# A change to a kernel

A Trainium2 kernel in raw Bass. Each change is traced through the code before it is run; then its result is given, and at the end why.

## The inputs

From the reference program:

~~~python
D_MODEL = 1024
BATCH = 1
SEQ = 512
DEPTH = 1
N_META = 16
D_MIX = D_MODEL
GLA_HEADS = 4
GLA_DK = D_MIX // 4 // GLA_HEADS
GLA_DV = D_MIX // 2 // GLA_HEADS
GLA_RANK = 16
GLA_TAU = 16.0
GLA_CHUNK = 64
GLA_PAD = GLA_CHUNK - N_META
SWA_HEADS = 8
SWA_KV_HEADS = 2
SWA_GROUP = SWA_HEADS // SWA_KV_HEADS
SWA_HD = D_MIX // 2 // SWA_HEADS
SWA_WINDOW = 128
SWA_BLOCK = 128
ROPE_DIM = SWA_HD // 4
ROPE_THETA = 500000.0
D_FF = 4 * D_MODEL
EPS = 1e-5
IN_SIZES = (GLA_HEADS * GLA_DK,
            GLA_HEADS * GLA_DK,
            GLA_HEADS * GLA_DV,
            GLA_HEADS * GLA_DV,
            GLA_RANK,
            SWA_HEADS * SWA_HD,
            SWA_KV_HEADS * SWA_HD,
            SWA_KV_HEADS * SWA_HD)
D_IN = sum(IN_SIZES)
CHUNK = 64
Q_BLOCK = 128
EPS_2 = 1e-6
DA_HEADS = 8
DA_HEAD_DIM = 64
DA_WIDTH = DA_HEADS * 2 * DA_HEAD_DIM
ROPE_THETA_2 = 10000.0
ML_HEADS = 4
ML_WIDTH = D_MODEL
ML_HEAD_DIM = ML_WIDTH // ML_HEADS
CONV_WIDTH = 4
D_FF_2 = 2816
def setup_inputs(seed=0):
    out = dict(first_inputs(seed))
    for name, value in second_inputs(seed + 1).items():
        if name != "x":
            out[name + "_2"] = value
    return out
def setup_inputs(seed=0):
    import zlib
    import numpy as np
    out = dict(_drawn_inputs(seed))
    spreads = {}
    factors = {'norm_mix_w': 2.874,
     'gla_norm_w': 5.855,
     'sinks': 64.0,
     'norm_ff_w': 3.049,
     'lambda_q1_2': 23.524,
     'lambda_k1_2': 64.0,
     'lambda_q2_2': 4.304,
     'lambda_k2_2': 2.802,
     'g_subln_2': 4.623,
     'conv_b_2': 8.0,
     'ml_skip_2': 8.0,
     'g_mlnorm_2': 7.05,
     'g_ff2_2': 3.032}
    for name, (base, spread) in spreads.items():
        noise = np.random.default_rng([zlib.crc32(name.encode()), seed]).standard_normal(out[name].shape)
        drawn = base * np.exp(spread * noise) if base else spread * noise
        out[name] = __import__('jax').numpy.asarray(drawn.astype(out[name].dtype))
    for name, factor in factors.items():
        out[name] = (out[name] * factor).astype(out[name].dtype)
    return out
~~~

## The kernel

This version passes the check below. Parts that the changes do not touch are left out, as marked.

~~~python
from contextlib import ExitStack
import numpy as np
import concourse.bass as bass
from concourse import mybir
F32 = mybir.dt.float32
F32R = mybir.dt.float32r
I32 = mybir.dt.int32
ALU = mybir.AluOpType
ACT = mybir.ActivationFunctionType
AX = mybir.AxisListType
P = 128
T = 512
META = 16
D = 1024
KT = D // P
NB = T // P
NEG = -1.0e30
GH, GDK, GDV, RANK = 4, 64, 128, 16
# ... lines 19 to 25 left out
MH, MHD = 4, 256
# ... lines 27 to 30 left out
STAGES, SPLITS, AHEAD = 3, 4, 3
SQ0 = 1552
IN1 = ([("lr", 1536)] + [("gk", 256 + P * j) for j in range(2)] + [("gq", P * j) for j in range(2)] + [("sk", 2064), ("sv", 2192)]
       + [("sq", SQ0 + 64 * j) for j in range(4)] + [("gr", 1024)] + [("gv", 512 + P * j) for j in range(4)]
       + [("gr", 1024 + P * j) for j in range(1, 4)])
# ... lines 36 to 42 stand in the diff
SIDE = [("ga", 5 * D + P * j) for j in range(8)] + [("gb", 6 * D + P * j) for j in range(8)] + \
       [("op", 4 * D + P * j) for j in range(8)] + [("xm", 3 * D + P * j) for j in range(8)]
C_IN1 = 0
C_OUT1 = C_IN1 + len(IN1)
# ... lines 47 to 58 left out
assert (C_IN1 + 12) % 2 == 0 and (C_IN2 + 15) % 2 == 0 and SPLITS % 2 == 0
# ... lines 60 to 97 left out
def build(nc, t, out):
    ctx = ExitStack()
    with ctx:
        def sb(name, shape, dt=F32):
            return ctx.enter_context(nc.sbuf_tensor(name, shape, dt))
        def sem(name):
            return ctx.enter_context(nc.semaphore(name))
        bank = [ctx.enter_context(nc.psum_tensor(f"bank{b}", [P, T], F32)) for b in range(8)]
        stage = sb("stage", [P, STAGES, 1024])
        whi = sb("whi", [P, SPLITS, 1024], F32R)
        wlo = sb("wlo", [P, SPLITS, 1024], F32R)
# ... lines 109 to 116 stand in the diff
        arena = sb("arena", [P, TILES * T])
        def tl(k, n=1):
            return arena[:, k * T:(k + n) * T]
        def tiles(k, n):
            return tl(k, n).rearrange("p (a t) -> p a t", a=n)
        ident = sb("ident", [P, P])
        ones = sb("ones", [P, P])
        rows4 = sb("rows4", [MH, MH, P])
        par = sb("par", [P, 196])
# ... lines 126 to 132 stand in the diff
            at += int(np.prod(t[name].shape)) // P
        assert at == 196 and pcol["b_ada_2"] == 124
        def pc(name, k=0):
            return par[:, pcol[name] + k:pcol[name] + k + 1]
# ... lines 137 to 141 left out
        sinks = sb("sinks_b", [P, SH])
        eps = sb("eps", [P, 2])
        inv_d_gain = sb("inv_d_gain", [P, 9])
        inv_d, gain23 = inv_d_gain[:, 0:1], inv_d_gain[:, 1:9]
        b_if = sb("b_if_c", [8, 1])
        wgu = sb("wgu", [RANK, 256])
        wif = sb("wif", [P, 24, 8])
        landed = [sem(f"landed{s}") for s in range(STAGES)]
        chunk_hi, chunk_lo, chunk_done = sem("chunk_hi"), sem("chunk_lo"), sem("chunk_done")
# ... lines 151 to 154 left out
        S = {}
        def s(name):
            if name not in S:
                S[name] = sem(name)
            return S[name]
# ... lines 160 to 166 left out
        def cols(w, c0, n=P):
            return w[:, c0:c0 + n].rearrange("(k p) n -> p k n", p=P)
        def source(c):
            if c < C_OUT1:
                name, c0 = IN1[c]
                if name == "sq":
                    return [(cols(t["w_in"][0], c0, 64), (0, 64)), (cols(t["w_in"][0], c0 + 256, 64), (64, 128))]
                return [(cols(t["w_in"][0], c0), (0, P))]
            if c < C_FF1:
                w, n0 = t["w_out"][0], (c - C_OUT1) * P
                half = D // 2
# ... lines 178 to 224 left out
        gq, gk = tiles(0, 2), tiles(2, 2)
        gr = tiles(6, 4)
        gv = tl(10, 4).rearrange("p (b v) -> p b v", b=NB)
        sqk = tiles(14, 5)
        sv = tl(19).rearrange("p (b v) -> p b v", b=NB)
        levels = tl(22, 2).bitcast(I32).rearrange("p (l i) -> p l i", l=8)
        window = tl(24)[:, 0:272]
        tabs = sb("tabs", [P, 2, META + T])
# ... lines 233 to 236 left out
        kdT = tl(35, 2).rearrange("p (c k) -> p c k", c=NB)
        on = [tl(41), tl(42)]
        state = tl(0, 4).rearrange("p (c j v) -> p c j v", c=NB, j=2)
# ... lines 240 to 254 stand in the diff
        rot = tiles(26, 5)
        SW = [tl(k, 5)[:, 0:2176].rearrange("p (u k) -> p u k", u=8) for k in (0, 35)]
        PT = tl(5, 6).rearrange("p (u q) -> p u q", u=6)
# ... lines 258 to 282 left out
        after = sb("after", [P, P])
# ... lines 284 to 286 left out
        l4 = lrT[0:MH, 0:T]
# ... lines 288 to 313 left out
        def _(sp):
# ... lines 315 to 317 left out
            def load(c):
# ... lines 319 to 321 left out
                for src, at in parts:
                    dst = stage[:, c % STAGES, :].rearrange("p (k n) -> p k n", k=src.shape[1] if at is None else KT)
                    if at is not None:
                        dst = dst[at[0], at[1], :] if C_OUT1 <= c < C_FF1 else dst[:, :, at[0]:at[1]]
                    sp.dma_start(dst, src).then_inc(landed[c % STAGES], 16)
            def load_ffn(c0, i, static, steps):
                for j, src in enumerate(steps):
                    c = c0 + j
                    sp.wait_ge(chunk_lo, c - STAGES + 1)
                    dst = stage[:, (static + j) % STAGES, :]
                    if src.shape[-1] == P:
                        dst = dst.rearrange("p (k n) -> p k n", k=KT)
                    sp.dma_start(dst, src).then_inc(landed[(static + j) % STAGES], 16)
# ... lines 335 to 377 left out
        def _(act):
            link = Link(act, s("act_link"))
            A_ = nc.scalar.activation
            def hi(c, static=None):
                static = c if static is None else static
                if isinstance(c, int):
                    if c >= CHUNKS:
                        return
                    if c >= SPLITS:
                        act.wait_ge(chunk_done, c - SPLITS + 1)
                else:
                    i, per, base = c
                    act.wait_ge(chunk_done, i * per + (base - SPLITS + 1))
                wait_landed(act, c, static)
                A_(whi[:, static % SPLITS, :], stage[:, static % STAGES, :], ACT.Copy).then_inc(chunk_hi, 1)
            act.dma_start(ident[:, :], t["c_ident"]).then_inc(s("ident_loaded"), 16)
            def split_hi(n, kt, src, shift=0.0):
                if n > 0 and kt == 0:
                    act.wait_ge(chunk_done, split_last[n - 1] + 1)
# ... lines 397 to 401 left out
            def square(k, kt):
                act.wait_ge(H_added, norm_H[k] + kt + 1)
                dst = sq[kt % 2]
                if k in SUMMED:
                    if kt == 0:
                        dst = sq_sum
# ... lines 408 to 411 left out
                A_(dst, H[:, kt, :], ACT.Square).then_inc(s("sq_ready"), 1)
# ... lines 413 to 416 left out
            def norm(k, first=0):
# ... lines 418 to 431 left out
                for kt in range(KT):
                    act.wait_ge(s("u_ready"), 8 * split_seq[k] + kt + 1)
                    m = {3: 0, 4: 3, 5: 6}.get(k)
                    split_hi(split_no[k], kt, u0[kt % 4], 0.0 if m is None else mods[:, 8 * m + kt:8 * m + kt + 1])
# ... lines 436 to 444 left out
            for kt in range(5, KT):
                act.wait_ge(s("xt_done"), kt + 1)
                A_(H[:, kt, :], bank[kt % 4][:, :], ACT.Copy).then_inc(s("start_copied"), 1)
            act.wait_ge(s("xt_out"), PAR_OUT)
            for kt in range(KT):
                act.wait_ge(s("xt_done"), turned_at(kt))
# ... lines 451 to 458 stand in the diff
            def level_decay(lv):
                act.wait_ge(s("diff_ready"), lv + 1)
                d = DE[lv % 2]
                A_(d, d, ACT.Exp, scale=1 / 16.0).then_inc(s("decay_ready"), 1)
            def place(n):
# ... lines 464 to 466 left out
                for k0 in range(0, P, 2 * w):
                    for par_ in range(2):
                        for cp in range(2):
                            src = bank[4 + 2 * par_ + cp][:, :].rearrange("p (c h i) -> p c h i", c=2, h=2)
                            ins = A_(AT[k0:k0 + w, 2 * cp:2 * cp + 2, par_::2, k0 + w:k0 + 2 * w],
                                     src[k0:k0 + w, :, :, k0 + w:k0 + 2 * w], ACT.Copy)
                ins.then_inc(s("selected"), 1)
            def soft_gate():
                act.wait_ge(s("z_ready"), 1)
                for j in range(2):
                    A_(T1[:, j, :], bank[5 + j][:, :], ACT.Abs, bias=pc("b_gate", j))
                    link(A_(e1m[:, j, :], bank[7][:, j * META:(j + 1) * META], ACT.Abs, bias=pc("b_gate", j)))
                A_(T1, T1, ACT.Exp, scale=-1.0)
                link(A_(e1m, e1m, ACT.Exp, scale=-1.0))
                A_(T1, T1, ACT.Ln, bias=1.0)
                A_(e1m, e1m, ACT.Ln, bias=1.0).then_inc(s("softplus"), 1)
            def fetch_rotated():
                act.wait_ge(s("rot_zero"), 1)
                act.wait_ge(s("in1_out"), in1_slot(10) + 1)
                act.wait_ge(s("lv_done"), len(LEVELS) + 1)
                for hb in (0, 64):
                    for x, y in ((0, 8), (8, 0)):
                        act.dma_start(rot[hb + x:hb + x + 8, :, :], sqk[hb + y:hb + y + 8, :, :]).then_inc(s("rot_in"), 16)
                        act.dma_start(skmrot[hb + x:hb + x + 8, :], skm[hb + y:hb + y + 8, :]).then_inc(s("rot_in"), 16)
# ... lines 491 to 495 left out
                A_(e1m, e1m, ACT.Exp, scale=1 / 16.0)
                A_(decay, gg[:, :, META + P - 1::P], ACT.Exp, scale=1 / 16.0).then_inc(s("kdecay_ready"), 1)
            def take_turned():
# ... lines 499 to 507 stand in the diff
                    for h in range(GH):
# ... lines 509 to 515 stand in the diff
                    key_decays()
                if c == 14:
# ... lines 518 to 523 stand in the diff
                    level_decay(c - 5)
                if 7 <= c < 7 + PLACED:
# ... lines 526 to 547 stand in the diff
                    ins = A_(lrT[:, META:], b[0:RANK, :], ACT.Copy)
                elif name == "gq":
                    ins = A_(gq[:, j, :], b, ACT.Copy, scale=GDK ** -0.5)
                elif name == "gv":
                    for x in range(2):
                        ins = A_(gv[:, 2 * x:2 * x + 2, (j - 1) * P:(j + 1) * P],
                                 bank[(sl - 1 + x) % 3][:, :].rearrange("p (b v) -> p b v", b=2), ACT.Copy)
                        if x == 0:
                            ins.then_inc(s("in1_out"), 1)
                elif name == "sk":
                    ins = A_(sqk[:, 4, :], b, ACT.Copy)
                elif name == "sv":
                    ins = A_(tl(25), b, ACT.Copy)
                elif name == "sq":
                    ins = A_(sqk[:, j, :], b, ACT.Copy, scale=SHD ** -0.5)
# ... lines 563 to 573 stand in the diff
            act.wait_ge(s("ovar"), 1)
            A_(rsg, ssg, ACT.Sqrt).then_inc(s("ostd"), 1)
            def sw_exp(b):
                m = b % 2
# ... lines 578 to 582 left out
                A_(rs[m], rs[m], ACT.Copy).then_inc(s("sw_exp"), 1)
            sw_exp(0)
            sw_exp(1)
            for b in range(NB):
                if b:
                    act.wait_ge(s("sw_o"), b)
                for n, (g, kb) in enumerate(turns(b)):
                    act.wait_ge(s("sw_pt"), turned[b] + n + 1)
                    src, dst = bank[4 + (turned[b] + n) % 2], PT[:, 3 * g + kb, :]
                    if kb < 2:
                        ins = A_(dst, src[:, :], ACT.Copy)
                    else:
                        ins = A_(dst[0:META, :], src[0:META, :], ACT.Copy)
# ... lines 596 to 606 left out
            def ffn1_group(g, chunk, last=False):
                hi(*chunk(0))
                for j in range(2):
                    act.wait_ge(chunk_done, 4 * g + (C_FF1 + j + 1))
# ... lines 611 to 617 left out
            def ffn2_group(g, base, hid0, chunk, last=False):
                hi(*chunk(0))
                for j in range(2):
                    act.wait_ge(chunk_done, 6 * g + (base + 2 * j + 1))
# ... lines 622 to 624 left out
                    A_(hidhi[:, j, :], hid_t[j], ACT.Copy).then_inc(hid_rounded, 1)
# ... lines 626 to 661 left out
            for n, (name, c0) in enumerate(IN2):
# ... lines 663 to 668 left out
                act.wait_ge(chunk_done, c + 1)
# ... lines 670 to 682 left out
            def store_side(n, b):
# ... lines 684 to 687 left out
                A_(outst[n % 2], b, ACT.Copy).then_inc(s("side_out"), 1)
# ... lines 689 to 701 left out
            for i in range(UNITS + 1):
                if i < UNITS:
                    b, h = divmod(i, AH)
                    N = (b + 1) * P
# ... lines 706 to 714 left out
                if i < UNITS:
                    act.wait_ge(chunk_done, C_SIDE + i + 1)
# ... lines 717 to 720 left out
                    A_(amT[i % 2][:, 0:b + 1, :], bank[4][:, 0:N].rearrange("p (b q) -> p b q", q=P), ACT.Copy).then_inc(s("amt_out"), 1)
# ... lines 722 to 730 left out
            for m in range(3):
# ... lines 732 to 735 left out
                for pair in range(2):
                    c = C_QKV + 2 * m + pair
                    hi(c + AHEAD)
                    for q in range(4):
                        if q < 3:
                            act.wait_ge(s("qkv_done"), 3 * (c - C_QKV) + q + 1)
                        else:
                            act.wait_ge(chunk_done, c + 1)
                        A_((Ct, B, Dt)[m][:, 4 * pair + q, :], bank[q][:, :], ACT.Copy).then_inc(s("qkv_out"), 1)
# ... lines 745 to 760 left out
            for i in range(8):
# ... lines 762 to 766 left out
                A_(heads, bank[i % 4][:, :].rearrange("p (h v) -> p h v", h=2), ACT.Copy).then_inc(s("vt_out"), 1)
            def pa_evac(n):
                hi(C_PA + n + AHEAD)
                act.wait_ge(chunk_done, C_PA + n + 1)
                if n:
                    act.wait_ge(s("pa_spilled"), 16 * n)
                A_(pa_st, bank[pa_bank[n]][:, :], ACT.Copy).then_inc(s("pa_out"), 1)
# ... lines 774 to 778 left out
            def weights(h):
                for J in range(NB):
# ... lines 781 to 784 left out
                    N = T - J * P
                    A_(Wb[i % 2][:, 0:N], bank[i % 2][:, 0:N], ACT.Exp, bias=cT[:, 4 * J + h:4 * J + h + 1]).then_inc(s("wb_ready"), 1)
# ... lines 787 to 789 left out
            for h in range(MH):
# ... lines 791 to 796 left out
                A_(ssm[:, 4:5], ssm[:, 0:1], ACT.Copy).then_inc(s("mss"), 1)
# ... lines 798 to 840 left out
        def _(pe):
            mm = nc.tensor.matmul
            def three(out, sh, sl, mh, ml, start, stop, **kw):
                mm(out, sh, mh, start=start, stop=False, **kw)
                mm(out, sh, ml, start=False, stop=False, **kw)
                return mm(out, sl, mh, start=False, stop=stop, **kw)
            def w(st, kt, n=P):
                return (whi[:, st % SPLITS, kt * n:(kt + 1) * n], wlo[:, st % SPLITS, kt * n:(kt + 1) * n])
# ... lines 849 to 858 left out
            def project_two(c, outs, filling, lag):
                wait_split(c)
                for step in range(KT + lag):
                    for n, kt in ((0, step), (1, step - lag)):
# ... lines 863 to 869 left out
                        if kt == KT - 1:
                            ins.then_inc(chunk_done, 1)
# ... lines 872 to 879 left out
            def norm(k, free):
                for semaphore, value in free:
                    pe.wait_ge(semaphore, value)
                if k in SUMMED:
                    pe.wait_ge(s("sq_summed"), 5 * SUMMED[k] + 5)
                    mm(bank[7][:, :], ones[:, :], sq_sum, start=True, stop=False).then_inc(s("sq_used"), 1)
                    if k == 2:
                        pe.wait_ge(s("sqg_summed"), 5)
                        mm(bank[6][:, :], ones[:, :], sqg_sum, start=True, stop=False).then_inc(s("sqg_used"), 1)
                    for m in range(2):
                        pe.wait_ge(s("sq_ready"), 8 * IDX[k] + 7 + m)
                        mm(bank[7][:, :], ones[:, :], sq[m], start=False, stop=(m == 1)).then_inc(s("sq_used"), 1)
                        if k == 2:
                            pe.wait_ge(s("sqg_ready"), 7 + m)
                            mm(bank[6][:, :], ones[:, :], sqg[m], start=False, stop=(m == 1)).then_inc(s("sqg_used"), 1)
# ... lines 895 to 897 left out
            for kt in range(KT):
                if kt >= 4:
                    pe.wait_ge(s("xt_out"), kt - 3)
                for b in range(NB):
                    ins = nc.tensor.transpose(bank[kt % 4][:, b * P:(b + 1) * P], xrow[b][:, kt * P:(kt + 1) * P], ident[:, :])
                ins.then_inc(s("xt_done"), 1)
            pe.wait_ge(s("par_loaded"), 16 * len(PARAMS))
            nc.tensor.transpose(bank[7][:, 0:124], tl(10)[0:124, 0:P], ident[0:124, 0:124])
            nc.tensor.transpose(bank[7][:, 124:196], tl(11)[0:72, 0:P], ident[0:72, 0:72]).then_inc(s("xt_done"), 1)
            def turn_rows(kt):
                for b in range(NB):
                    ins = nc.tensor.transpose(bank[4 + kt % 4][:, b * P:(b + 1) * P], xnorm[b][:, kt * P:(kt + 1) * P], ident[:, :])
# ... lines 910 to 915 left out
            for kt in range(KT):
                ins = nc.tensor.transpose(bank[3][:, kt * META:(kt + 1) * META], mnorm[:, kt * P:(kt + 1) * P], ident[0:META, 0:META])
            ins.then_inc(s("xt_done"), 1)
            def project_turning(c, out):
                wait_split(c)
                for kt in range(KT):
                    pe.wait_ge(x_ready, kt + 1)
                    if kt + 4 < KT:
                        turn_rows(kt + 4)
                    ins = three(out, *w(c, kt), xhi[:, kt, :], xlo[:, kt, :], kt == 0, kt == KT - 1)
                return ins
# ... lines 927 to 937 stand in the diff
                    pe.wait_ge(s("in1_out"), 5)
                    pe.wait_ge(s("g_ready"), 1)
                else:
# ... lines 941 to 943 left out
                for c in range(NB):
                    for h in range(GH):
                        r0, j, t0 = 64 * (h % 2), h // 2, c * P
                        col = ((c % 2) * 2 + j) * P
                        ins = mm(bank[4 + 2 * (h % 2) + c // 2][:, col:col + P], k[r0:r0 + 64, j, t0:t0 + P],
                                 q[r0:r0 + 64, j, t0:t0 + P], start=True, stop=True)
                ins.then_inc(s("lv_done"), 1)
            def turn_keys():
                pe.wait_ge(s("kd_made"), 1)
                pe.wait_ge(s("selected"), 8)
                for c in range(NB):
                    for j in range(2):
# ... lines 956 to 970 stand in the diff
                ins.then_inc(s("st_done"), 1)
            def linear_out():
                pe.wait_ge(s("st_ready"), 1)
                for c in range(NB):
                    for j in range(2):
                        mm(bank[4 + c][:, j * 256:(j + 1) * 256], T1[:, j, c * P:(c + 1) * P], state[:, c, j, :],
                           start=(j == 0), stop=False, skip_group_check=True)
                    for h in range(GH):
# ... lines 979 to 985 stand in the diff
                if paired and c % 2:
                    continue
                if sl + paired >= 3:
                    pe.wait_ge(s("in1_out"), sl + paired - 2)
                if paired:
# ... lines 991 to 1007 stand in the diff
                        ins = nc.tensor.transpose(bank[(sl + 1) % 3][:, b * P:(b + 1) * P], tl(25)[:, b * P:(b + 1) * P], ident[:, :])
                    ins.then_inc(s("sv_t"), 1)
                if c == 1:
# ... lines 1011 to 1019 left out
            def sw_scores(b):
                for n, h in enumerate(HEADS):
# ... lines 1022 to 1027 left out
                    mm(out[:, k0:272], q, keys_w[r0:r0 + 64, at + k0:at + 272], start=True, stop=True).then_inc(s("sw_s"), 1)
            def out_turn(c):
                pe.wait_ge(s("on_ready"), c + 1)
                for h in range(GH):
                    ins = nc.tensor.transpose(bank[4 + c][:, h * P:(h + 1) * P], on[c % 2][:, h * P:(h + 1) * P], ident[:, :])
                ins.then_inc(s("ot_done"), 1)
            pe.wait_ge(s("rope_done"), 2)
            pe.wait_ge(s("in1_out"), in1_slot(len(IN1) - 1) + 1)
# ... lines 1036 to 1063 left out
            for c in range(C_OUT1, C_FF1):
# ... lines 1065 to 1067 left out
                project(c, bank[n % 4][:, :], filling=1 if n == 0 else None).then_inc(chunk_done, 1)
            def ffn_group(g, base, per, hb, hid0, first, filling=None, static=None, before_down=None):
                n1 = per - 2
                c0, st = (g * per + base), static
                if first:
                    project_two(c0, [bank[0][:, :], bank[1][:, :]], filling, 2 if n1 == 2 else 0)
                for j in range(2 if first else 0, n1):
                    if not first:
                        pe.wait_ge(H_added, g * 8 + (hb - 8 + 4 + j + 1))
                    project(c0 + j, bank[j][:, :], static=st + j).then_inc(chunk_done, 1)
                def down(j, x):
                    ins = three(bank[(4 + x) % 8][:, :], *w(st + n1 + j, x), hidhi[:, j, :], hidlo[:, j, :], j == 0, j == 1)
                    if x == KT - 1:
                        ins.then_inc(chunk_done, 1)
# ... lines 1082 to 1085 left out
                for j in range(2):
                    pe.wait_ge(hid_ready, g * 2 + (hid0 + j + 1))
                    wait_split(c0 + n1 + j)
# ... lines 1089 to 1118 left out
            for n, (name, _) in enumerate(IN2):
# ... lines 1120 to 1126 left out
                if n >= 4:
                    pe.wait_ge(s("in2_out"), n - 3 + (name in PAIRED))
                if name in PAIRED:
                    project_pair(c, [bank[n % 4], bank[(n + 1) % 4]]).then_inc(chunk_done, 2)
                else:
                    project(c, out).then_inc(chunk_done, 1)
# ... lines 1133 to 1173 left out
            for i in range(UNITS + 1):
                if i < UNITS:
                    if i:
                        pe.wait_ge(s("side_out"), i)
                    project(C_SIDE + i, bank[6][:, :]).then_inc(chunk_done, 1)
# ... lines 1179 to 1192 left out
            for k in range(6):
# ... lines 1194 to 1196 left out
                for q in range(4):
# ... lines 1198 to 1200 left out
                    for kt in range(2):
                        if k % 4 == 0 or m == 0 or m == 2:
                            pe.wait_ge(x_ready, 8 * (5 if m < 2 else 6) + 2 * head + kt + 1)
                        col = (2 * (q // 2) + kt) * MHD + e * P
                        ins = three(bank[q][:, :], whi[:, c % SPLITS, col:col + P], wlo[:, c % SPLITS, col:col + P],
                                    xhi[:, 2 * head + kt, :], xlo[:, 2 * head + kt, :], kt == 0, kt == 1)
                    ins.then_inc(chunk_done if q == 3 else s("qkv_done"), 1)
# ... lines 1208 to 1216 left out
            def pa_chunk(n):
                project(C_PA + n, bank[pa_bank[n]][:, :], filling=7 if n == 0 else None).then_inc(chunk_done, 1)
# ... lines 1219 to 1231 left out
            def pb_part(n, part):
# ... lines 1233 to 1237 left out
                if kt == KT - 1:
                    ins.then_inc(chunk_done, 1)
            def head_scores(h):
                for J in range(NB):
                    i, N = h * NB + J, T - J * P
# ... lines 1243 to 1247 left out
                    mm(bank[i % 2][:, 0:P], ident[:, :], after[:, :], start=False, stop=True).then_inc(s("wexp_in"), 1)
# ... lines 1249 to 1289 left out
            for n in range(3, KT):
                if n >= 4:
                    pe.wait_ge(s("merged"), n - 3)
                project(C_PB + n, bank[n % 4][:, :]).then_inc(chunk_done, 1)
            for n in range(KT):
# ... lines 1295 to 1297 left out
                project(C_OUT2 + n, bank[n % 4][:, :], filling=9 if n == 0 else None).then_inc(chunk_done, 1)
# ... lines 1299 to 1303 left out
            for i in range(2 * NB):
                half, b = divmod(i, NB)
                if b == 0:
                    pe.wait_ge(H_added, H_base["FFB"] + 8 * (G_FF2 - 1) + 4 * (half + 1))
# ... lines 1308 to 1311 left out
        def _(dve):
            V = nc.vector
            link = Link(dve, s("dve_link"))
            def lo(c, static=None):
# ... lines 1316 to 1323 left out
                V.tensor_tensor(wlo[:, static % SPLITS, :], stage[:, static % STAGES, :],
                                whi[:, static % SPLITS, :].bitcast(F32), ALU.subtract).then_inc(chunk_lo, 1)
            def split_lo(n, kt, src, shift=None):
                dve.wait_ge(s("x_rounded"), 8 * n + kt + 1)
                if shift is None:
                    ins = V.tensor_tensor(xlo[:, kt, :], src, xhi[:, kt, :].bitcast(F32), ALU.subtract)
                else:
                    ins = V.scalar_tensor_tensor(out=xlo[:, kt, :], in0=src, scalar=shift, in1=xhi[:, kt, :].bitcast(F32),
                                                 op0=ALU.add, op1=ALU.subtract)
# ... lines 1333 to 1342 left out
            def norm(k, before_use=None):
                rstd_of(k)
                if before_use is not None:
# ... lines 1346 to 1350 left out
                for kt in range(KT + 1):
# ... lines 1352 to 1355 left out
                                               op0=ALU.mult, op1=ALU.mult).then_inc(s("u_ready"), 1)
                    if kt:
                        dve.wait_ge(s("u_ready"), 8 * seq + kt)
# ... lines 1359 to 1364 stand in the diff
            V.memset(ss5, 1.0)
            link(V.memset(sc[:, 0:1], 0.0))
            V.memset(sc[:, 1:2], 1.0).then_inc(s("consts"), 1)
# ... lines 1368 to 1378 left out
            for kt in range(KT):
                dve.wait_ge(s("x_rounded"), kt + 1)
                V.scalar_tensor_tensor(out=xlo[:, kt, :], in0=bank[4 + kt % 4][:, :], scalar=pc("norm_mix_w", kt),
                                       in1=xhi[:, kt, :].bitcast(F32), op0=ALU.mult, op1=ALU.subtract).then_inc(x_ready, 1)
                if kt in (1, 3):
# ... lines 1384 to 1393 stand in the diff
                v = tl(25)[:, 128 * j:128 * j + 128]
                link(V.tensor_tensor_reduce(junk, v[:, 0:64], v[:, 64:128], 1.0, 0.0, ALU.mult, ALU.add, lam[:, j:j + 1]))
            V.tensor_copy(junk[:, 0:1], sc[:, 1:2]).then_inc(s("lam_sums"), 1)
            dve.wait_ge(s("lam_exp"), 1)
            link(V.tensor_scalar(lam[:, 4:5], lam[:, 2:3], lam[:, 3:4], LAMBDA_INIT, ALU.subtract, ALU.add))
# ... lines 1399 to 1412 left out
            def diff(lv):
# ... lines 1414 to 1419 left out
                V.tensor_tensor(d1, r, first, ALU.subtract)
                V.tensor_tensor(d2, second, r, ALU.subtract).then_inc(s("diff_ready"), 1)
            def scale(lv):
# ... lines 1423 to 1428 left out
                V.tensor_tensor(halves(KL[lv % 2], n)[0], e1, halves(gk, n)[0], ALU.mult).then_inc(s("ql_ready"), 1)
# ... lines 1430 to 1452 left out
            def key_diffs():
                dve.wait_ge(s("ql_ready"), len(LEVELS) - 1)
                last = bx.rearrange("p j (c t) -> p j c t", c=NB)
                V.tensor_tensor(DE[1].rearrange("p j (c t) -> p j c t", c=NB),
                                last[:, :, :, P - 1:P].to_broadcast([P, 2, NB, P]), last, ALU.subtract)
                V.tensor_tensor(e1m, gg[:, :, META - 1:META].to_broadcast([P, 2, META]), gg[:, :, 0:META],
                                ALU.subtract).then_inc(s("kdiff_ready"), 1)
            def decayed_keys():
# ... lines 1461 to 1464 left out
                V.tensor_tensor(kdm, e1m, mk, ALU.mult).then_inc(s("kd_made"), 1)
# ... lines 1466 to 1475 left out
            def states():
                link(V.memset(tl(0, 4), 0.0))
                dve.wait_ge(s("st_done"), 1)
                for n in range(NB):
                    for j in range(2):
                        for hh in range(2):
                            r, c0 = slice(64 * hh, 64 * hh + 64), 128 * hh
                            src = bank[4 + n][r, j * 256 + c0:j * 256 + c0 + P]
                            dst = state[r, n, j, c0:c0 + P]
# ... lines 1485 to 1491 left out
            for c in range(C_IN1, C_OUT1):
# ... lines 1493 to 1498 left out
                elif c == 5:
                    dve.wait_ge(s("in1_out"), 5)
# ... lines 1501 to 1577 left out
            for c in range(C_OUT1, C_FF1):
                lo(c + AHEAD)
                n = c - C_OUT1
                dve.wait_ge(chunk_done, c + 1)
# ... lines 1582 to 1584 left out
            def add_quad(g, base, per, quad, gate, then_norm=None):
                for x in range(4 * quad, 4 * quad + 4):
                    if x < KT - 1:
                        dve.wait_ge(acc_done, g * 7 + (acc0[base] + x + 1))
                    else:
                        dve.wait_ge(chunk_done, g * per + (base + per))
# ... lines 1591 to 1596 left out
            def ffn_group(g, base, per, gate, chunk, then_norm=None):
                hid0 = HID0[base]
                lo(*chunk(0))
                for j in range(2):
# ... lines 1601 to 1604 left out
                    else:
                        dve.wait_ge(chunk_done, g * per + (base + 2 * j + 2))
# ... lines 1607 to 1612 left out
                    V.tensor_tensor(hidlo[:, j, :], hid_t[j], hidhi[:, j, :].bitcast(F32), ALU.subtract).then_inc(hid_ready, 1)
# ... lines 1614 to 1697 left out
            for i in range(UNITS + 1):
                if i < UNITS:
                    b, h = divmod(i, AH)
                    N = (b + 1) * P
# ... lines 1702 to 1776 left out
            def weigh(h):
                for J in range(NB):
                    i, N = h * NB + J, T - J * P
                    dve.wait_ge(s("wb_ready"), i + 1)
                    dve.wait_ge(s("kq_done"), i + 1)
                    V.scalar_tensor_tensor(out=PTm[h % 2][:, offs[J]:offs[J] + N], in0=bank[2 + i % 2][:, 0:N], scalar=MHD ** -0.5,
                                           in1=Wb[i % 2][:, 0:N], op0=ALU.mult, op1=ALU.mult).then_inc(s("pm_ready"), 1)
# ... lines 1784 to 1825 left out
            for n in range(KT):
# ... lines 1827 to 1831 left out
                dve.wait_ge(chunk_done, C_PB + n + 1)
# ... lines 1833 to 1837 left out
            for n in range(KT):
                lo(C_OUT2 + n + AHEAD)
                dve.wait_ge(chunk_done, C_OUT2 + n + 1)
# ... lines 1841 to 1858 left out
            for n in range(2 * NB):
                b, half = divmod(n, 2)
                V.scalar_tensor_tensor(out=tl(n), in0=bank[ybank(NB * half + b)][:, :], scalar=yss[:, 4 + b:5 + b],
                                       in1=grow[:, half * T:(half + 1) * T], op0=ALU.mult, op1=ALU.mult).then_inc(s("y_out"), 1)
        @block.gpsimd
        def _(pool):
# ... lines 1865 to 1867 left out
            for name in PARAMS:
# ... lines 1869 to 1873 left out
                dst = tl(10)[row:row + rows, 0:P] if name != "b_ada_2" else tl(11)[0:rows, 0:P]
                pool.dma_start(dst, src).then_inc(s("par_loaded"), 16)
                row += rows
            pool.dma_start(rows4[:, :, :], t["c_rows"]).then_inc(s("const_loaded"), 16)
            pool.dma_start(wgu[:, :], t["w_gate_up"][0]).then_inc(s("const_loaded"), 16)
# ... lines 1879 to 1904 left out
            for n in range(total):
# ... lines 1906 to 1913 left out
                dst = acc if kt == 0 else t_ada
# ... lines 1915 to 1952 left out
            for h in range(MH):
                if h == MH - 1:
                    pool.wait_ge(s("kq_done"), MH * NB)
                    for dst, name in ((B, "ga"), (Ct, "gb")):
                        pool.dma_start(dst, spill[name].rearrange("k p t -> p k t")).then_inc(s("gates_in"), 16)
# ... lines 1958 to 1989 left out
~~~

## The check

Each version is built for the chip and then run in the instruction-level simulator with its race detector on. The run must end, and the outputs must be finite and agree with the reference within bounds. A version can fail by a data race, a semaphore race, a deadlock, NaN or inf, wrong values, a read of memory that it has not written, or a refusal by the build. The simulator fills memory that was never written with NaN and refuses most reads of bytes that still belong to an earlier tile. The race detector takes semaphore waits and drains, with what follows from them, as order. Queue order serves between TensorE's matmuls and transposes, except in the row-tile case below; on another engine it does not order a compute instruction's write after an earlier compute instruction's read, whatever the distance. It also counts as data races, when nothing orders them, two engines on one PSUM bank and 32-partition quadrant, reads included; two matmuls from different row tiles of one tiling mode into one bank and quadrant; and two Pool instructions in which different Q7 cores both read or both write the same 16 partitions, the cores being counted from each operand's start partition. A wait on an engine's compute instruction covers its earlier compute instructions. Most reads of SBUF or PSUM bytes last written under another tensor's name are refused, padding included.

## Change 1, to the kernel above

~~~diff
--- before.py
+++ after.py
@@ -36,7 +36,8 @@
 SV_TURN = 8
 def in1_slot(c):
     return c + (c > SV_TURN)
-WITH_META = ["gk", "lr", "gv", "sk", "sv"]
+META_AFTER = {0: (0, 1), 2: (1, 2), 6: (5, 2), 13: (12, 2), 15: (14, 2)}
+DONE_LATER = [1, 5]
 IN2 = ([("q", P * j) for j in range(8)] + [("k", D + P * j) for j in range(7)] + [("v", 2 * D + P * j) for j in range(8)]
        + [("k", D + P * 7)])
 PAIRED = ["gv", "v"]
@@ -109,8 +110,8 @@
         H = sb("H", [P, KT, T])
         xhi = sb("xhi", [P, KT, T], F32R)
         xlo = sb("xlo", [P, KT, T], F32R)
-        mhi = sb("mhi", [P, KT, META], F32R)
-        mlo = sb("mlo", [P, KT, META], F32R)
+        MW = 32
+        msel = sb("msel", [P, META])
         hidhi = sb("hidhi", [P, 2, T], F32R)
         hidlo = sb("hidlo", [P, 2, T], F32R)
         TILES = 43
@@ -126,7 +127,7 @@
         mods = sb("mods", [P, 72])
         sc = sb("sc", [P, 64])
         small = sb("small", [P, 256])
-        um = sb("um", [P, KT, META])
+        um = sb("um", [P, KT, MW])
         pcol, at = {}, 0
         for name in PARAMS:
             pcol[name] = at
@@ -240,15 +241,14 @@
         gg = sb("gg", [P, 2, META + T])
         msc = tl(20)
         mk = msc[:, 0:32].rearrange("p (j t) -> p j t", j=2)
-        mvT = msc[:, 32:96].rearrange("p (j t) -> p j t", j=4)
         skm = msc[:, 96:112]
-        svmT = msc[:, 112:128]
         skmrot = msc[:, 128:144]
         kdm = msc[:, 144:176].rearrange("p (j t) -> p j t", j=2)
         e1m = msc[:, 176:208].rearrange("p (j t) -> p j t", j=2)
         kdmT = msc[0:META, 208:464]
         decay = msc[:, 464:472].rearrange("p (j c) -> p j c", j=2)
         vm = tl(21)[0:META, :]
+        mp_lr, mp_gk, mp_s, mp_gv = tl(9)[:, 0:RANK], tl(7)[:, 0:256], tl(7)[:, 256:512], tl(8)
         svm = tl(24)[0:META, 272:400]
         lrT = sb("lrT", [RANK, META + T])
         T1 = tiles(4, 2)
@@ -451,8 +451,6 @@
                 A_(xhi[:, kt, :], bank[4 + kt % 4][:, :], ACT.Copy, scale=pc("norm_mix_w", kt)).then_inc(s("x_rounded"), 1)
                 if kt in (1, 3):
                     hi(1 + kt // 2)
-            act.wait_ge(s("um_ready"), 1)
-            A_(mhi[:, :, :], um[:, :, :], ACT.Copy).then_inc(s("start_copied"), 1)
             act.wait_ge(s("lam_sums"), 1)
             A_(lam[:, 2:4], lam[:, 0:2], ACT.Exp).then_inc(s("lam_exp"), 1)
             A_(silu_c, par[:, pcol["c_2"]:pcol["c_2"] + KT], ACT.Silu).then_inc(s("silu_c"), 1)
@@ -499,9 +497,21 @@
                 act.wait_ge(s("kt_done"), 1)
                 for q in range(2):
                     A_(kdT[:, 2 * q:2 * q + 2, :], bank[4 + q][:, :].rearrange("p (c k) -> p c k", c=2), ACT.Copy)
-                A_(kdmT, bank[6][0:META, 0:256], ACT.Copy)
-                A_(svm, bank[6][0:META, 256:384], ACT.Copy)
-                A_(vm, bank[7][0:META, :], ACT.Copy).then_inc(s("kt_out"), 1)
+                A_(kdmT, bank[6][0:META, 0:256], ACT.Copy).then_inc(s("kt_out"), 1)
+            def meta_part(dst, c0):
+                A_(dst, bank[3][:, c0:c0 + dst.shape[1]], ACT.Copy).then_inc(s("meta_out"), 1)
+            def meta_sum(n):
+                act.wait_ge(s("meta_sum"), n)
+                if n == 1:
+                    ins = A_(lrT[:, 0:META], bank[3][0:RANK, 272:288], ACT.Copy)
+                elif n == 2:
+                    ins = A_(mk, bank[3][:, 0:2 * META].rearrange("p (j t) -> p j t", j=2), ACT.Copy)
+                elif n == 3:
+                    A_(svm, bank[3][0:META, 256:384], ACT.Copy)
+                    ins = A_(skm, bank[3][:, 384:384 + META], ACT.Copy)
+                else:
+                    ins = A_(vm, bank[3][0:META, :], ACT.Copy)
+                ins.then_inc(s("meta_out"), 1)
             def out_squares():
                 for c in range(NB):
                     act.wait_ge(s("o_done"), c + 1)
@@ -509,7 +519,6 @@
                         link(A_(tl(35)[:, 0:P], bank[4 + c][:, h * P:(h + 1) * P], ACT.Square,
                                 accum_out=ssg[:, c * GH + h:c * GH + h + 1]))
                 A_(tl(35)[:, 0:1], ssg[:, 0:1], ACT.Copy).then_inc(s("oss"), 1)
-            nmeta = 0
             for c, (name, c0) in enumerate(IN1):
                 hi(c + AHEAD)
                 if c == 12:
@@ -518,6 +527,9 @@
                     fetch_rotated()
                 if name in PAIRED and c % 2 == 0:
                     continue
+                if c == 1:
+                    meta_sum(1)
+                    soft_gate()
                 if c == 5:
                     level_decay(1)
                 if 7 <= c <= 11:
@@ -526,22 +538,13 @@
                     place(c - 6)
                 if c == 16:
                     take_turned()
+                    meta_sum(4)
                 if c == 18:
                     out_squares()
                 act.wait_ge(chunk_done, c + 1)
                 sl = in1_slot(c)
                 b = bank[sl % 3][:, :]
                 j = sum(1 for x in IN1[:c] if x[0] == name)
-                if name == "gv":
-                    for jj in (j - 1, j):
-                        A_(mvT[:, jj, :], bank[3][:, nmeta * META:(nmeta + 1) * META], ACT.Copy)
-                        nmeta += 1
-                elif name in WITH_META:
-                    pm = bank[3][:, nmeta * META:(nmeta + 1) * META]
-                    nmeta += 1
-                    dst = {"gk": lambda: mk[:, j, :], "lr": lambda: lrT[:, 0:META],
-                           "sk": lambda: skm, "sv": lambda: svmT}[name]()
-                    A_(dst, pm[0:RANK] if name == "lr" else pm, ACT.Copy)
                 if name == "gk":
                     ins = A_(gk[:, j, :], b, ACT.Copy)
                 elif name == "lr":
@@ -563,11 +566,14 @@
                 elif name == "gr":
                     ins = A_(gr[:, j, :], b, ACT.Silu)
                 ins.then_inc(s("in1_out"), 1)
+                if c in META_AFTER:
+                    meta_part(*{0: (mp_lr, 256), 2: (mp_gk, 0), 6: (mp_s, 256), 13: (mp_gv[:, 0:256], 0),
+                                15: (mp_gv[:, 256:512], 256)}[c])
+                if c in (3, 7):
+                    meta_sum(c // 3 + 1)
                 if c == SV_TURN:
                     act.wait_ge(s("sv_t"), 1)
                     A_(sv, bank[(sl + 1) % 3][:, :].rearrange("p (b v) -> p b v", b=NB), ACT.Copy).then_inc(s("in1_out"), 1)
-                if c == 1:
-                    soft_gate()
                 if c == 4:
                     level_decay(0)
             A_(small[:, 255:256], eps[:, 0:1], ACT.Sqrt)
@@ -927,11 +933,42 @@
             def gate_low_rank():
                 pe.wait_ge(s("in1_out"), 1)
                 pe.wait_ge(s("const_loaded"), 16 * 13)
+                g = [wgu[:, j * P:(j + 1) * P] for j in range(2)]
                 for j in range(2):
-                    g = wgu[:, j * P:(j + 1) * P]
-                    mm(bank[5 + j][:, :], g, lrT[:, META:], start=True, stop=True)
-                    ins = mm(bank[7][:, j * META:(j + 1) * META], g, lrT[:, 0:META], start=True, stop=True)
+                    mm(bank[5 + j][:, :], g[j], lrT[:, META:], start=True, stop=True)
+                pe.wait_ge(s("meta_out"), 2)
+                for j in range(2):
+                    ins = mm(bank[7][:, j * META:(j + 1) * META], g[j], lrT[:, 0:META], start=True, stop=True)
                 ins.then_inc(s("z_ready"), 1)
+            def meta_parts(c):
+                c0, n = META_AFTER[c]
+                if c == 0:
+                    pe.wait_ge(s("um_ready"), 2)
+                else:
+                    pe.wait_ge(s("meta_out"), {2: 2, 6: 4, 13: 4, 15: 6}[c])
+                col, N = {0: (256, RANK), 2: (0, 256), 6: (256, 256), 13: (0, 256), 15: (256, 256)}[c]
+                for half in range(2):
+                    for x in (whi, wlo):
+                        for g in range(4):
+                            kt = 4 * half + g
+                            v = (x[:, 0, kt * P:kt * P + N] if n == 1 else
+                                 x[:, c0 % SPLITS:c0 % SPLITS + 2, kt * P:(kt + 1) * P]).bitcast(F32)
+                            ins = mm(bank[3][32 * g:32 * g + 32, col:col + N], um[:, kt, :], v,
+                                     start=(half == 0 and x is whi), stop=(half == 1 and x is wlo), skip_group_check=True)
+                return ins
+            def meta_sums(n):
+                pe.wait_ge(s("meta_out"), (1, 3, 5, 8)[n - 1])
+                if n == 1:
+                    ins = mm(bank[3][0:RANK, 272:288], mp_lr, msel[:, :], start=True, stop=True)
+                elif n == 2:
+                    for j in range(2):
+                        ins = mm(bank[3][:, j * META:(j + 1) * META], mp_gk[:, j * P:(j + 1) * P], msel[:, :], start=True, stop=True)
+                elif n == 3:
+                    mm(bank[3][:, 384:384 + META], mp_s[:, 0:P], msel[:, :], start=True, stop=True)
+                    ins = mm(bank[3][0:META, 256:384], msel[:, :], mp_s[:, P:2 * P], start=True, stop=True)
+                else:
+                    ins = mm(bank[3][0:META, :], msel[:, :], mp_gv, start=True, stop=True)
+                ins.then_inc(s("meta_sum"), 1)
             def level(n):
                 if n == 0:
                     q, k = gq, gk
@@ -956,15 +993,14 @@
                         nc.tensor.transpose(bank[4 + c // 2][:, (c % 2) * 256 + j * P:(c % 2) * 256 + (j + 1) * P],
                                             DE[1][:, j, c * P:(c + 1) * P], ident[:, :])
                 for j in range(2):
-                    nc.tensor.transpose(bank[6][0:META, j * P:(j + 1) * P], kdm[:, j, :], ident[:, :])
-                nc.tensor.transpose(bank[6][0:META, 256:384], svmT, ident[:, :])
-                pe.wait_ge(s("in1_out"), in1_slot(15) + 1)
-                for j in range(4):
-                    ins = nc.tensor.transpose(bank[7][0:META, j * P:(j + 1) * P], mvT[:, j, :], ident[:, :])
+                    ins = nc.tensor.transpose(bank[6][0:META, j * P:(j + 1) * P], kdm[:, j, :], ident[:, :])
                 ins.then_inc(s("kt_done"), 1)
             def state_parts():
+                meta_sums(4)
                 pe.wait_ge(s("kt_out"), 1)
-                for n in range(NB):
+                for n in (1, 2, 3, 0):
+                    if n == 0:
+                        pe.wait_ge(s("meta_out"), 9)
                     for j in range(2):
                         k, v = (kdmT[:, j * P:(j + 1) * P], vm) if n == 0 else (kdT[:, n - 1, j * P:(j + 1) * P], gv[:, n - 1, :])
                         ins = mm(bank[4 + n][:, j * 256:(j + 1) * 256], k, v[:, j * 256:(j + 1) * 256], start=True, stop=True)
@@ -979,7 +1015,6 @@
                         ins = mm(bank[4 + c][:, h * P:(h + 1) * P], AT[:, c, h, :], gv[:, c, h * P:(h + 1) * P],
                                  start=False, stop=(h == GH - 1), skip_group_check=True)
                     ins.then_inc(s("o_done"), 1)
-            nmeta = 0
             for c, (name, c0) in enumerate(IN1):
                 sl, paired = in1_slot(c), name in PAIRED
                 out = bank[sl % 3][:, :]
@@ -991,17 +1026,13 @@
                     project_pair(c, [bank[sl % 3], bank[(sl + 1) % 3]])
                 else:
                     ins = project(c, out) if c else project_turning(c, out)
-                if name in WITH_META:
-                    if nmeta == 0:
-                        pe.wait_ge(s("xm_ready"), 1)
-                    else:
-                        pe.wait_ge(s("in1_out"), sl)
-                    for cc in range(c, c + 1 + (name in PAIRED)):
-                        pm = bank[3][:, nmeta * META:(nmeta + 1) * META]
-                        nmeta += 1
-                        for kt in range(KT):
-                            ins = three(pm, *w(cc, kt), mhi[:, kt, :], mlo[:, kt, :], kt == 0, kt == KT - 1)
-                ins.then_inc(chunk_done, 2 if name in PAIRED else 1)
+                last = c + paired
+                if last in META_AFTER:
+                    ins = meta_parts(last)
+                if c not in DONE_LATER:
+                    ins.then_inc(chunk_done, 2 if paired or c - 1 in DONE_LATER else 1)
+                if c in (1, 3, 7):
+                    meta_sums(c // 3 + 1)
                 if c == SV_TURN:
                     pe.wait_ge(s("in1_out"), sl - 1)
                     for b in range(NB):
@@ -1359,6 +1390,7 @@
                         split_lo(split_no[k], kt - 1, u0[(kt - 1) % 4],
                                  None if m is None else mods[:, 8 * m + kt - 1:8 * m + kt])
             V.memset(ones[:, :], 1.0)
+            V.memset(um[:, :, :], 0.0)
             V.memset(eps[:, 0:1], EPS1)
             V.memset(eps[:, 1:2], EPS2)
             V.memset(inv_d, 1.0 / D)
@@ -1384,10 +1416,11 @@
                     lo(1 + kt // 2)
             dve.wait_ge(s("xt_done"), META_T)
             g = par[:, pcol["norm_mix_w"]:pcol["norm_mix_w"] + KT]
-            V.tensor_tensor(um[:, :, :], bank[3][:, 0:P].rearrange("p (k t) -> p k t", k=KT),
+            V.tensor_tensor(um[:, :, 0:META], bank[3][:, 0:P].rearrange("p (k t) -> p k t", k=KT),
                             g.unsqueeze(2).to_broadcast([P, KT, META]), ALU.mult).then_inc(s("um_ready"), 1)
-            dve.wait_ge(s("start_copied"), 4)
-            V.tensor_tensor(mlo[:, :, :], um[:, :, :], mhi[:, :, :].bitcast(F32), ALU.subtract).then_inc(s("xm_ready"), 1)
+            link(V.tensor_tensor(msel[:, :], ident[:, 0:META], ident[:, 32:32 + META], ALU.add))
+            link(V.tensor_tensor(msel[:, :], msel[:, :], ident[:, 64:64 + META], ALU.add))
+            V.tensor_tensor(msel[:, :], msel[:, :], ident[:, 96:96 + META], ALU.add).then_inc(s("um_ready"), 1)
             dve.wait_ge(s("const_loaded"), 16 * 13)
             junk = tl(26)[:, 0:64]
             for j in range(2):
~~~

### Trace

1. Hunks in order.
 - Constants: `WITH_META` becomes `META_AFTER` and `DONE_LATER = [1, 5]`.
 - Buffers: `mhi` and `mlo` go, `msel` [P,16] arrives, `um` widens to 32 columns. `mvT` and `svmT` go. `mp_lr`, `mp_gk`, `mp_s`, `mp_gv` are views of tiles 9, 7, 7, 8.
 - ScalarE: the `mhi` copy (a `start_copied` increment) goes. `take_turned` shrinks. `meta_part` and `meta_sum` use bank 3 and `meta_out`. `soft_gate` moves before chunk 1's evacuation.
 - TensorE: `gate_low_rank` waits on `meta_out`. `meta_parts` and `meta_sums` are new. `turn_keys` shrinks, `state_parts` is reordered, `chunk_done` increments change.
 - VectorE: `um` memset, partial `um` write, three adds into `msel`, `xm_ready` gone.

2. Space: 1024 bytes per partition leave with `mhi` and `mlo`. `um` adds 512 and `msel` 64, so the total shrinks.

3. Arithmetic. `meta_parts` puts kt = g and kt = 4+g into partitions 32g to 32g+31. `um` columns 16 to 31 are zero from the memset. `msel` is 1 at p = t, 32+t, 64+t, 96+t, so the sum matmul adds the four quadrants. In each quadrant the first `whi` matmul has start, and the other three accumulate. Chunk 0 uses 16 weight columns and `lr` has RANK 16. Slots `c0 % 4` are 1-2, 1-2, 0-1, 2-3 and never wrap. The values come out right.

4. Operands. The stationary operand `um` is F32 and the moving one is bitcast to F32. Its free size is 16 or 256, below 512. Each output starts at partition 32g, a legal column tile, and all use the full 128 rows, so no row tiles differ. The moving view for n == 2 is [128,2,128] against an output of [32,256]: equal counts. Whether the builder asks for more is not printed.

5. First writes. The `um` memset precedes `link(V.memset(sc[:, 0:1], 0.0))`, whose wait covers it before the partial write. `ident` is read after the `xt_done` wait, and the TensorE transposes had read it already. The chain of `msel` adds is linked, and `um_ready` reaches 2 at the last. `meta_parts(0)` waits for 2, which also orders it after VectorE's read of bank 3.

6. Do weight slots live long enough? `hi(5)` overwrites slot 1 after `chunk_done` ≥ 2. Chunk 1 makes no increment, and chunk 2 adds 2 after `meta_parts(2)`. The same holds for 5 and 6. Slots stay intact.

7. Does the opening deadlock? ScalarE c = 0: evacuates, `meta_part` gives `meta_out` 1. TensorE c = 1: projects, `meta_sums(1)` waits for 1. ScalarE c = 1: `meta_sum(1)` gives 2, then waits on `z_ready`. `gate_low_rank` waits for 2 and then signals (its call site is among the left-out lines after `if c == 1:`). TensorE c = 2 needs only `meta_out` 2 and its split. `chunk_done` becomes 3, and ScalarE passes its wait for 2. No cycle.

8. Full `meta_out` count on ScalarE: 1 part(0), 2 sum 1, 3 part(2), 4 sum 2, 5 part(6), 6 sum 3 (c = 7), 7 part(13), 8 part(15), 9 sum 4. `meta_sums` waits 1, 3, 5, 8: each right. `meta_parts` waits `{2: 2, 6: 4, 13: 4, 15: 6}`. Entries 2 and 6 match the last bank 3 read before them. Entries 13 and 15 are lower than 6 and 7.

9. Is chunk 13 ordered against sum 3's bank 3 reads? TensorE at c = 12 has sl = 13, so it waits `in1_out` ≥ 13+1-2 = 12. ScalarE's increments: 8 after c = 7, 9 after c = 8, 10 for the `sv` turn, 11 after c = 9, 12 after c = 10. Sum 3 ran in iteration 7, before the twelfth increment, and a wait on a compute instruction covers the earlier compute instructions of that engine. The low constant 4 does no harm here.

10. Chunk 15. TensorE at c = 14 has sl = 15 and waits `in1_out` ≥ 15+1-2 = 14. Increment 13 is chunk 11. Increment 14 is the x = 0 copy of the chunk 13 evacuation, 15 its x = 1 copy, and only then `meta_part(mp_gv[:, 0:256], 0)` reads `bank[3][:, 0:256]` and makes `meta_out` 7. After the pair, `meta_parts(15)` waits `meta_out` ≥ 6, met since iteration 7, and writes `bank[3][32g:32g+32, 256:512]`. So TensorE writes bank 3 in all four quadrants while nothing printed says that ScalarE has finished reading columns 0 to 255 there.

11. Could another wait close it? The split of chunk 15 comes from `hi(15)` in ScalarE's iteration 12, before part(13), and `lo(15)` would be in VectorE's iteration 12. Chunk 14's split is earlier still. The left-out `level` calls could wait on `selected`. `place(c - 6)` in iteration 13 comes before that iteration's evacuation, so even its signal does not cover part(13). `turn_keys` waits for `selected` 8, but before the change it also needed `in1_out` 17, that is chunk 15 evacuated, so its call cannot come before the pair of chunk 14. The exact call sites are left out, yet no printed chain reaches increment 7.

12. Disjoint columns do not excuse it. The Trainium skill's PSUM page says a TensorE write and a ScalarE access in one bank and 32-partition quadrant collide even at different columns. The check treats that as a data race too. Data in columns 0 to 255 would survive the start flag, which clears bits only.

13. Remaining places. `gr` is tiles 6 to 9. Chunk 16 writes tile 7, after `mp_s` and `mp_gk` were read. Chunk 17 writes tile 8, after ScalarE has waited on `meta_sum` 4. Chunk 18 writes tile 9, long after `mp_lr`. `state_parts` does n = 0 last, after `meta_out` 9, and ScalarE makes 9 without needing it: `take_turned` waits only for `kt_done`. `mk` is written before `in1_out` reaches 5, for which VectorE waits. `svm` sits at columns 272 to 399 of tile 24, beside `window`. These hold.

14. Weighing: arithmetic, slots and progress look sound. The fault is the wait of 6 where the read of chunk 13's part makes 7, leaving TensorE's bank 3 writes of chunk 15 unordered with ScalarE's read. The residual doubt is an unseen wait after chunk 12. The forecast is a data race on PSUM bank 3.

Verdict before the run: it fails with a data race (chance of passing: 20 in 100).

### Result

The version failed with a data race.

~~~text
PsumBankConflict: PSUM bank conflict (core 0): PE WRITE(bank3) and the earlier Activation READ(bank3) both use PSUM bank 3, partitions 0-31, and nothing orders them: the earlier instruction is Activation instruction #108 and engine PE is only synchronized with Activation instructions through #106.
Prior Instruction I-886 : ACT Activation out=[dt.float32@arena_set+4096:[[22016, 128], [1, 256]]] in=[dt.float32@bank3_set:[[512, 128], [1, 256]], 0, 1, 0] func=ActivationFunctionType.Copy  update:S[meta_out]++1
Current Instruction I-3802 :  PE Matmult wait:S[meta_out]>=6 out=[dt.float32@bank3_set+256:[[512, 32], [1, 256]]] in=[dt.float32@whi_set+2048:[[4096, 128], [1024, 2], [1, 128]], dt.float32@um_set:[[256, 128], [1, 32]]] start_tensor_calc=True stop_tensor_calc=False tile_size=(128, 32) tile_position=(0, 0) 
~~~

## Trying a fix

Steps 8 to 11 found this: Activation #108 (I-886) is chunk 13's part read, PE synchronisation ends at #106, and I-3802 waits only `meta_out`>=6. Entry 15 must be 7; entry 13 becomes 6, the same slip that step 9 found covered.

~~~diff
--- before.py
+++ after.py
@@ -946,5 +946,5 @@
                     pe.wait_ge(s("um_ready"), 2)
                 else:
-                    pe.wait_ge(s("meta_out"), {2: 2, 6: 4, 13: 4, 15: 6}[c])
+                    pe.wait_ge(s("meta_out"), {2: 2, 6: 4, 13: 6, 15: 7}[c])
                 col, N = {0: (256, RANK), 2: (0, 256), 6: (256, 256), 13: (0, 256), 15: (256, 256)}[c]
                 for half in range(2):
~~~

Increment 7 is on the read of bank 3 itself, so the wait orders chunk 15's writes after it. ScalarE makes 7 from `chunk_done` 14 with no need of chunk 15, and 6 in iteration 7, so no deadlock appears. No count or space changes. The remaining risk is a later fault that this one hid, in `meta_sums(4)`, `state_parts` or left-out readers of `svm` and `skm`; the printed waits there hold. Chance of passing: 82 in 100.

The patched version passed the check.

The run confirms that waiting for the seventh `meta_out` increment orders chunk 15's part after ScalarE's bank 3 read; the patched version was not run on a chip. This cures the race. It gives up only the overlap of that read with chunk 15's part. Entry 13, not tested alone, adds no order beyond `in1_out` ≥ 12. The forecast's worry about a hidden later fault did not come true in the simulator.

## Why change 1 failed

The rule comes from the PSUM page of the Trainium skill: two engines on one bank and 32-partition quadrant conflict, even on disjoint columns. So some wait that the writer has passed has to reach the other engine's last read of that bank in the quadrants it writes.

Before the change, `pe.wait_ge(s("in1_out"), sl)` did this. ScalarE read its bank 3 part before the evacuation copies of the same chunk, so `in1_out` ≥ 15 at the last pair covered those reads. The change put `meta_part` after the evacuation.

On a chip an actual overlap would raise a collision, and the read would mostly get wrong values. Here TensorE's pair of projections lies between the met wait and the write, while ScalarE has two short copies to finish, so whether they would ever meet in time is unclear (not run).

The trace in hindsight. The forecast was right, by the true cause. Step 10 decided it, and the counts of steps 8, 9 and 10 hold when recounted. Step 11 rested partly on left-out call sites of `level` and `turn_keys` and on the left-out value of `PLACED`, which decides whether `place` runs in iteration 13 at all; the message settles that doubt, since no other wait reached the read. Step 9's claim that entry 13 does no harm agrees with the report naming chunk 15's write first. The patched version settles the smaller doubt of step 4 for the build, and those of steps 7 and 13 for the simulator only.

To carry over. When a PSUM bank is reused by turns under one counting semaphore, number every increment in the reader's program order and check that this wait, or another that the writer has already passed, reaches the last earlier read of that bank in the quadrants written, even when the columns differ.
